# Start-up reordering: pacing of the first weight loads behind the parameter loads, and the place of the parameter-column transpose on the tensor and vector engines

A Trainium2 kernel in raw Bass, reviewed for correctness before it was run.

## The reference

~~~python
import math
import jax, jax.numpy as jnp
from jax import lax
import numpy as np
D_MODEL = 1024
BATCH = 1
SEQ = 256
DEPTH = 2
CONV_WIDTH = D_MODEL // 2
CONV_K = 3
N_HEADS = 8
QK_NOPE_DIM = 64
QK_ROPE_DIM = 32
V_HEAD_DIM = 64
QK_HEAD_DIM = QK_NOPE_DIM + QK_ROPE_DIM
Q_LORA_RANK = 256
KV_LORA_RANK = 128
ROPE_THETA = 10000.0
Q_BLOCK = 128
N_BRANCHES = 2
IN_COLS = 3 * CONV_WIDTH + Q_LORA_RANK + KV_LORA_RANK + QK_ROPE_DIM + N_BRANCHES * D_MODEL
N_EXPERTS = 16
N_GROUPS = 4
EXPERTS_PER_GROUP = N_EXPERTS // N_GROUPS
TOP_K = 2
D_EXPERT = 256
D_SHARED = 256
EPS = 1e-6
kernel_name = "hybrid_conv_mla_grouped_moe_adaln_encoder"
def rmsnorm(x, g):
    xf = x.astype(jnp.float32)
    y = xf * lax.rsqrt(jnp.mean(xf * xf, axis=-1, keepdims=True) + EPS)
    return (y * g.astype(jnp.float32)).astype(x.dtype)
def rope(x, positions):
    half = QK_ROPE_DIM // 2
    inv_freq = ROPE_THETA ** (-jnp.arange(half, dtype=jnp.float32) / half)
    ang = positions.astype(jnp.float32)[..., None] * inv_freq
    cos = jnp.cos(ang)[:, :, None, :]
    sin = jnp.sin(ang)[:, :, None, :]
    xf = x.astype(jnp.float32)
    x1, x2 = xf[..., :half], xf[..., half:]
    out = jnp.concatenate([x1 * cos - x2 * sin, x2 * cos + x1 * sin], axis=-1)
    return out.astype(x.dtype)
def short_conv(u, w):
    pad = CONV_K // 2
    return lax.conv_general_dilated(
        u, w[:, None, :], window_strides=(1,), padding=[(pad, pad)],
        dimension_numbers=('NWC', 'WIO', 'NWC'), feature_group_count=u.shape[-1])
def block_attention(q, k, v):
    b, s, h, dq = q.shape
    nblk = s // Q_BLOCK
    scale = QK_HEAD_DIM ** -0.5
    qb = q.reshape(b, nblk, Q_BLOCK, h, dq).transpose(1, 0, 2, 3, 4)
    def one_block(qblk):
        sc = jnp.einsum('bqhd,bkhd->bhqk', qblk, k).astype(jnp.float32) * scale
        p = jax.nn.softmax(sc, axis=-1)
        return jnp.einsum('bhqk,bkhd->bqhd', p.astype(v.dtype), v)
    o = lax.map(one_block, qb)
    return o.transpose(1, 0, 2, 3, 4).reshape(b, s, h, v.shape[-1])
def mixer(h, positions, w_in, conv_w, g_q_a, w_uq, g_kv_a, w_ukv, g_qn, g_kn,
          w_conv_out, w_attn_out, w_o):
    b, s, _ = h.shape
    sizes = [CONV_WIDTH, CONV_WIDTH, CONV_WIDTH, Q_LORA_RANK, KV_LORA_RANK, QK_ROPE_DIM, D_MODEL]
    splits = [int(i) for i in np.cumsum(sizes)]
    proj = h @ w_in
    cb, cc, cx, cq, ckv, k_pe, ga, gb = jnp.split(proj, splits, axis=-1)
    ya = (cb * short_conv(cc * cx, conv_w)) @ w_conv_out
    q = (rmsnorm(cq, g_q_a) @ w_uq).reshape(b, s, N_HEADS, QK_HEAD_DIM)
    kv = (rmsnorm(ckv, g_kv_a) @ w_ukv).reshape(b, s, N_HEADS, QK_NOPE_DIM + V_HEAD_DIM)
    k_nope, v = kv[..., :QK_NOPE_DIM], kv[..., QK_NOPE_DIM:]
    k = jnp.concatenate(
        [k_nope, jnp.broadcast_to(k_pe[:, :, None, :], (b, s, N_HEADS, QK_ROPE_DIM))], axis=-1)
    q = rmsnorm(q, g_qn)
    k = rmsnorm(k, g_kn)
    q = jnp.concatenate([q[..., :QK_NOPE_DIM], rope(q[..., QK_NOPE_DIM:], positions)], axis=-1)
    k = jnp.concatenate([k[..., :QK_NOPE_DIM], rope(k[..., QK_NOPE_DIM:], positions)], axis=-1)
    o = block_attention(q, k, v).reshape(b, s, N_HEADS * V_HEAD_DIM)
    yb = o @ w_attn_out
    merged = jax.nn.sigmoid(ga) * ya + jax.nn.sigmoid(gb) * yb
    return merged @ w_o
def moe(h, w_router, b_router, w_e_gate, w_e_up, w_e_down, w_s_gate, w_s_up, w_s_down):
    scores = jax.nn.sigmoid(jnp.einsum('bsd,de->bse', h, w_router).astype(jnp.float32))
    biased = scores + b_router.astype(jnp.float32)
    grouped = biased.reshape(biased.shape[:-1] + (N_GROUPS, EXPERTS_PER_GROUP))
    group_score = lax.top_k(grouped, TOP_K)[0].sum(axis=-1)
    sel_group = jnp.argmax(group_score, axis=-1)
    expert_group = jnp.arange(N_EXPERTS) // EXPERTS_PER_GROUP
    masked = jnp.where(expert_group == sel_group[..., None], biased, -jnp.inf)
    _, idx = lax.top_k(masked, TOP_K)
    sel = jnp.take_along_axis(scores, idx, axis=-1)
    wts = sel / jnp.sum(sel, axis=-1, keepdims=True)
    combine = jnp.sum(jax.nn.one_hot(idx, N_EXPERTS, dtype=jnp.float32) * wts[..., None], axis=-2)
    a = jax.nn.silu(jnp.einsum('bsd,edf->bsef', h, w_e_gate)) * jnp.einsum('bsd,edf->bsef', h, w_e_up)
    a = a * combine.astype(h.dtype)[..., None]
    routed = jnp.einsum('bsef,efd->bsd', a, w_e_down)
    shared = (jax.nn.silu(h @ w_s_gate) * (h @ w_s_up)) @ w_s_down
    return routed + shared
def setup_inputs(seed: int = 0) -> dict:
    key = jax.random.key(seed)
    ks = jax.random.split(key, 32)
    f32 = jnp.float32
    def nrm(k, shape, fan_in, mult=1.0):
        return jax.random.normal(k, shape, f32) * (mult * fan_in ** -0.5)
    def gain(k, shape):
        return 1.0 + 0.02 * jax.random.normal(k, shape, f32)
    x = jax.random.normal(ks[0], (BATCH, SEQ, D_MODEL), f32)
    c = jax.random.normal(ks[1], (BATCH, D_MODEL), f32)
    offset = jax.random.randint(ks[2], (BATCH, 1), 0, SEQ, dtype=jnp.int32)
    positions = jnp.broadcast_to(jnp.arange(SEQ, dtype=jnp.int32)[None, :], (BATCH, SEQ)) + offset
    L = DEPTH
    return {
        'x': x,
        'c': c,
        'positions': positions,
        'w_ada': nrm(ks[3], (L, D_MODEL, 6 * D_MODEL), D_MODEL, 0.5),
        'b_ada': 0.01 * jax.random.normal(ks[4], (L, 6 * D_MODEL), f32),
        'g_mix': gain(ks[5], (L, D_MODEL)),
        'g_ffn': gain(ks[6], (L, D_MODEL)),
        'w_in': nrm(ks[7], (L, D_MODEL, IN_COLS), D_MODEL),
        'conv_w': nrm(ks[8], (L, CONV_K, CONV_WIDTH), CONV_K),
        'g_q_a': gain(ks[9], (L, Q_LORA_RANK)),
        'w_uq': nrm(ks[10], (L, Q_LORA_RANK, N_HEADS * QK_HEAD_DIM), Q_LORA_RANK),
        'g_kv_a': gain(ks[11], (L, KV_LORA_RANK)),
        'w_ukv': nrm(ks[12], (L, KV_LORA_RANK, N_HEADS * (QK_NOPE_DIM + V_HEAD_DIM)), KV_LORA_RANK),
        'g_qn': gain(ks[13], (L, QK_HEAD_DIM)),
        'g_kn': gain(ks[14], (L, QK_HEAD_DIM)),
        'w_conv_out': nrm(ks[15], (L, CONV_WIDTH, D_MODEL), CONV_WIDTH),
        'w_attn_out': nrm(ks[16], (L, N_HEADS * V_HEAD_DIM, D_MODEL), N_HEADS * V_HEAD_DIM),
        'w_o': nrm(ks[17], (L, D_MODEL, D_MODEL), D_MODEL),
        'w_router': nrm(ks[18], (D_MODEL, N_EXPERTS), D_MODEL),
        'b_router': 0.01 * jax.random.normal(ks[19], (N_EXPERTS,), f32),
        'w_e_gate': nrm(ks[20], (L, N_EXPERTS, D_MODEL, D_EXPERT), D_MODEL),
        'w_e_up': nrm(ks[21], (L, N_EXPERTS, D_MODEL, D_EXPERT), D_MODEL),
        'w_e_down': nrm(ks[22], (L, N_EXPERTS, D_EXPERT, D_MODEL), D_EXPERT),
        'w_s_gate': nrm(ks[23], (L, D_MODEL, D_SHARED), D_MODEL),
        'w_s_up': nrm(ks[24], (L, D_MODEL, D_SHARED), D_MODEL),
        'w_s_down': nrm(ks[25], (L, D_SHARED, D_MODEL), D_SHARED),
    }
def reference(x, c, positions, w_ada, b_ada, g_mix, g_ffn, w_in, conv_w, g_q_a, w_uq,
              g_kv_a, w_ukv, g_qn, g_kn, w_conv_out, w_attn_out, w_o, w_router, b_router,
              w_e_gate, w_e_up, w_e_down, w_s_gate, w_s_up, w_s_down):
    for l in range(DEPTH):
        mod = jax.nn.silu(c) @ w_ada[l] + b_ada[l]
        sh1, sc1, gt1, sh2, sc2, gt2 = jnp.split(mod[:, None, :], 6, axis=-1)
        h = rmsnorm(x, g_mix[l]) * (1 + sc1) + sh1
        x = x + gt1 * mixer(h, positions, w_in[l], conv_w[l], g_q_a[l], w_uq[l], g_kv_a[l],
                            w_ukv[l], g_qn[l], g_kn[l], w_conv_out[l], w_attn_out[l], w_o[l])
        h = rmsnorm(x, g_ffn[l]) * (1 + sc2) + sh2
        x = x + gt2 * moe(h, w_router, b_router, w_e_gate[l], w_e_up[l], w_e_down[l],
                          w_s_gate[l], w_s_up[l], w_s_down[l])
    return x
_drawn_inputs = setup_inputs
def setup_inputs(seed=0):
    import zlib
    import numpy as np
    out = dict(_drawn_inputs(seed))
    spreads = {}
    factors = {'g_q_a': 8.0, 'g_kv_a': 5.121, 'g_qn': 8.0, 'g_kn': 8.0}
    for name, (base, spread) in spreads.items():
        noise = np.random.default_rng([zlib.crc32(name.encode()), seed]).standard_normal(out[name].shape)
        drawn = base * np.exp(spread * noise) if base else spread * noise
        out[name] = __import__('jax').numpy.asarray(drawn.astype(out[name].dtype))
    for name, factor in factors.items():
        out[name] = (out[name] * factor).astype(out[name].dtype)
    return out
~~~

## The kernel before

This version passed the check below.

Parts that the change does not touch are left out, as marked.

~~~python
from contextlib import ExitStack
import numpy as np
import concourse.bass as bass
from concourse import mybir
from concourse.alu_op_type import AluOpType as ALU
ACT = mybir.ActivationFunctionType
AX = mybir.AxisListType
F32 = mybir.dt.float32
BF16 = mybir.dt.bfloat16
I32 = mybir.dt.int32
P = 128
EPS = 1e-6
ROPE_THETA = 10000.0
BANK = 512
SLOTS = 64
CHUNK = 4096
RING = 5
class Signal:
    def __init__(self, sem, per_layer=1):
        self.sem, self.per_layer = sem, per_layer
    def __call__(self, layer, n=1):
        return self.sem, layer * self.per_layer + n
def trunk(nc, x, c, positions, w_ada, b_ada, g_mix, g_ffn, w_in, conv_w, g_q_a, w_uq, g_kv_a, w_ukv,
          g_qn, g_kn, w_conv_out, w_attn_out, w_o, w_router, b_router, w_e_gate, w_e_up, w_e_down,
          w_s_gate, w_s_up, w_s_down, out):
    _, S, D = x.shape
    L = w_in.shape[0]
    CW = w_conv_out.shape[1]
    QR, KR = w_uq.shape[1], w_ukv.shape[1]
    E, F = w_e_gate.shape[1], w_e_gate.shape[3]
    DH = g_qn.shape[1]
    NH = w_uq.shape[2] // DH
    VD = w_attn_out.shape[1] // NH
    ND = w_ukv.shape[2] // NH - VD
    RD = DH - ND
    HALF = RD // 2
    GRP = 4
    EPG = E // GRP
    T = S // P
    C = D // P
    NB = CW // P
    LAT = QR + KR + RD
    QB = QR // P
    PAIRS = E // 2
    GROUPS = S // SLOTS
    EXTRAS = 8
    assert 2 * S // SLOTS <= EXTRAS
    ITERS = EXTRAS // 2
    SCALE = DH ** -0.5
    FC = F // P
    UNITS = 22
    F_LOADED = 6 * 16
# ... lines 53 to 57 left out
    with ExitStack() as ctx:
        def sb(name, shape, dt=F32):
            return ctx.enter_context(nc.sbuf_tensor(name, shape, dt))
        def signal(name, per_layer=1):
            return Signal(ctx.enter_context(nc.semaphore(name)), per_layer)
# ... lines 63 to 83 left out
        NPRM = 2 * C + QB + 1 + 3 * NB
        cols = sb("cols", [P, L * NPRM])
        c_act = sb("c_act", [P, C, 32])
        c_tmp = sb("c_tmp", [P, 2, C])
# ... lines 88 to 154 left out
        NF = E * (GROUPS - 1)
        LEAD = 32
# ... lines 157 to 166 left out
        psum = ctx.enter_context(nc.psum_tensor("psum", [P, 8, BANK], F32))
# ... lines 168 to 170 left out
        c_psum = signal("c_column_in_psum")
        params_loaded = signal("params_loaded")
        bias_loaded = [signal(f"ada_bias{i}_loaded") for i in range(2)]
        latw_loaded = signal("latw_loaded")
# ... lines 175 to 177 left out
        vconsts = signal("vector_consts_ready")
        cols_psum = signal("param_columns_in_psum")
        cols_ready = signal("param_columns_ready")
        c_tanh = signal("c_tanh_ready")
        c_ready = signal("c_act_ready")
        angles_ready = signal("angles_ready")
        rope_ready = signal("cos_sin_ready")
# ... lines 185 to 327 left out
        def loaded(key):
            n = number[key]
            return slot_loaded[n % RING].sem, 16 * len(pieces_before(n))
        def pieces_before(n):
            return [q for i in range(n % RING, n + 1, RING) for q in chunks[i][0]]
        PRM = {}
        at = 0
        for l in range(L):
            for name, n in (("g_mix", C), ("g_ffn", C), ("g_q_a", QB), ("g_kv_a", 1), ("conv", 3 * NB)):
                PRM[name, l] = at
                at += n
        NROWS = at
        def col(name, l, i, n=1):
            return cols[:, PRM[name, l] + i:PRM[name, l] + i + n]
        sc_of = lambda l, which: mod_cols[:, l % 2, 0, C:2 * C] if which == 0 else mod_cols[:, l % 2, 2, 0:C]
        sh_of = lambda l, which: mod_cols[:, l % 2, 0, 0:C] if which == 0 else mod_cols[:, l % 2, 1, C:2 * C]
        block = ctx.enter_context(nc.Block())
        @block.sync
        def _(sp):
            sp.wait_ge(c_loaded.sem, 16)
            def load_pair(l, j):
                slots = [ring[:, number["extra", l, k] % RING, :] for k in range(3)]
                for k in range(2):
                    e = sp.value_load(extra_expert[0:1, bass.ds(2 * j + k, 1)], min_val=0, max_val=E - 1)
                    dst = slots[k].rearrange("p (c n) -> p c n", c=C)
                    for at, w in ((0, w_e_gate), (F, w_e_up)):
                        sp.dma_start(dst[:, :, at:at + F], w[l, bass.ds(e, 1)].rearrange("e (c p) n -> p (e c) n", p=P)) \
                            .then_inc(x_loaded_w.sem, 16)
                    dst = slots[2].rearrange("p (k n) -> p k n", k=2 * FC)
                    sp.dma_start(dst[:, k * FC:(k + 1) * FC, :],
                                 w_e_down[l, bass.ds(e, 1)].rearrange("e (c p) n -> p (e c) n", p=P)) \
                        .then_inc(x_loaded_w.sem, 16)
            def load_first_extras(l):
                for k in range(3):
                    sp.wait_ge(*chunks[number["extra", l, k] - RING][1])
                sp.wait_ge(*extras_ready(l))
                listed = sp.value_load(n_extras[0:1, 0:1], min_val=0, max_val=EXTRAS)
                with sp.If(listed > 0):
                    load_pair(l, 0)
                return listed
            def load_further_extras(l, listed):
                before = sp.value_load(passes_before[0:1, 0:1], min_val=0, max_val=L * ITERS)
                with sp.Fori(1, ITERS) as j:
                    with sp.If(listed > 2 * j):
                        sp.wait_ge(x_free.sem, j + before + 1)
                        load_pair(l, j)
            for n, (pieces, _) in enumerate(chunks):
                for l in range(L):
                    if n == number["extra", l, 0]:
                        listed = load_first_extras(l)
                    if n == number["extra", l, 2] + RING - 2:
                        load_further_extras(l, listed)
                if n >= RING and pieces:
                    sp.wait_ge(*chunks[n - RING][1])
                for rows, a, at, src in pieces:
                    width = src.shape[2]
                    dst = ring[:, n % RING, :].rearrange("p (k n) -> p k n", k=rows)[:, a:a + src.shape[1], at:at + width]
                    sp.dma_start(dst, src).then_inc(slot_loaded[n % RING].sem, 16)
                if n == 0:
                    sp.dma_start(x_sb[:, :, :], x[0].rearrange("(t p) d -> p t d", p=P)).then_inc(x_loaded.sem, 16)
                    sp.wait_ge(params_loaded.sem, 16 * (7 * L + 2 + T))
                for l in range(L):
                    if n == number["cc", l]:
                        if l:
                            sp.wait_ge(*up_psum(l - 1, 2 * T))
                        sp.dma_start(uq_sb, w_uq[l].rearrange("(c p) n -> p c n", p=P)).then_inc(latw_loaded.sem, 16)
                        sp.dma_start(ukv_sb, w_ukv[l]).then_inc(latw_loaded.sem, 16)
                    if n == number["shared", l]:
                        if l:
                            sp.wait_ge(*s_down_psum(l - 1))
                        sp.dma_start(sdown_sb[:, :, :], w_s_down[l].rearrange("(c p) n -> p c n", p=P)) \
                            .then_inc(sdown_loaded.sem, 16)
            load_further_extras(L - 1, listed)
            sp.wait_ge(*moe_added(L - 1))
            sp.dma_start(out[0].rearrange("(t p) d -> p t d", p=P), x_sb[:, :, :]).then_inc(out_stored.sem, 16)
            sp.wait_ge(out_stored.sem, 16)
        @block.gpsimd
        def _(gp):
            step = [0]
            def link(ins):
                step[0] += 1
                ins.then_inc(pool.sem, 1)
                gp.wait_ge(pool.sem, step[0])
            link(gp.memset(ident[:, :], 0.0))
            gp.affine_select(out=ident[:, :], in_=ident[:, :], compare_op=ALU.not_equal, fill=1.0, base=0,
                             pattern=[[-1, P]], channel_multiplier=1).then_inc(consts.sem, 1)
            link(gp.memset(tri[:, :], 1.0))
            gp.affine_select(out=tri[:, :], in_=tri[:, :], compare_op=ALU.is_gt, fill=0.0, base=0,
                             pattern=[[1, P]], channel_multiplier=-1).then_inc(consts.sem, 1)
            gp.memset(ones[:, :], 1.0).then_inc(consts.sem, 1)
            gp.iota(ids_i, pattern=[[1, SLOTS]], base=-2 * S, channel_multiplier=0).then_inc(consts.sem, 1)
            gp.iota(count_i, pattern=[[1, E + 1]], base=0, channel_multiplier=0).then_inc(consts.sem, 1)
            gp.memset(minus_half[:, :], -0.5).then_inc(consts.sem, 1)
            gp.wait_ge(*consts(0, 6))
            def power(l, n, width):
                gp.wait_ge(*ms_ready(l, n))
                gp.tensor_tensor(rstd[:, 0:width], mean_sq[:, 0:width], minus_half[:, 0:width], ALU.pow) \
                    .then_inc(rstd_ready.sem, 1)
                gp.wait_ge(*rstd_ready(l, n))
            def gates(l, which):
                gp.wait_ge(*ada_row_ready(0, 3 * l + 2 + which))
                if l:
                    gp.wait_ge(*(mix_added if which == 0 else moe_added)(l - 1))
                first = 0 if which == 0 else 2
                for j in range(2):
                    q = 32 * (first + j)
                    ins = gp.partition_broadcast(gate_rows[:, which, j * BANK:(j + 1) * BANK], ada_row[q:q + 1, :], P)
                    if j == 0:
                        link(ins)
                ins.then_inc(gate_ready.sem, 1)
                gp.wait_ge(*gate_ready(l, which + 1))
            for l in range(L):
                power(l, 1, T)
                power(l, 2, 2 * T)
                power(l, 3, 2 * NH)
                power(l, 4, 2 * NH)
                gates(l, 0)
                gates(l, 1)
                power(l, 5, T)
        @block.scalar
        def _(act):
# ... lines 449 to 458 left out
            for l in range(L):
                for name, src in (("g_mix", g_mix[l]), ("g_ffn", g_ffn[l]), ("g_q_a", g_q_a[l]), ("g_kv_a", g_kv_a[l])):
                    a = PRM[name, l]
                    n = src.shape[0] // P
                    act.dma_start(rows[a:a + n, :], src.rearrange("(c p) -> c p", p=P)).then_inc(params_loaded.sem, 16)
                a = PRM["conv", l]
                act.dma_start(rows[a:a + 3 * NB, :], conv_w[l].rearrange("k (c p) -> (k c) p", p=P)) \
                    .then_inc(params_loaded.sem, 16)
                act.dma_start(head_gain[:, l, 0, :], g_qn[l].partition_broadcast(P)).then_inc(params_loaded.sem, 16)
                act.dma_start(head_gain[:, l, 1, :], g_kn[l].partition_broadcast(P)).then_inc(params_loaded.sem, 16)
            act.dma_start(b_router_sb[:, :], b_router.partition_broadcast(P)).then_inc(params_loaded.sem, 16)
            act.dma_start(router_sb[:, :, :], w_router.rearrange("(c p) e -> p c e", p=P)) \
                .then_inc(params_loaded.sem, 16)
            for t in range(T):
                act.dma_start(pos_i[:, t:t + 1], positions[0, t * P:(t + 1) * P].rearrange("(p o) -> p o", o=1)) \
                    .then_inc(params_loaded.sem, 16)
            def mod_columns(s, bank):
                act.wait_ge(*ada_turned(0, s + 1))
# ... lines 477 to 620 left out
                    act.wait_ge(*combT_psum(l, b + 1))
                    nc.scalar.activation(combT[:, 2 * b:2 * b + 2, :].rearrange("p j s -> p (j s)"),
                                         psum[:, 4 + b, :], ACT.Identity).then_inc(combT_act.sem, 1)
                def copy_y(i):
                    act.wait_ge(*down_psum(l, 2 * i + 1))
                    nc.scalar.activation(y[:, 0:BANK], psum[:, 7, :], ACT.Identity).then_inc(y_act.sem, 1)
                for i in range(PAIRS + 1):
                    if i < PAIRS:
                        act.wait_ge(*gu_psum(l, 2 * i + 2))
                        nc.scalar.activation(e_tanh[:, i % 2, :], psum[:, 4 + i % 2, 0:F], ACT.Tanh, scale=0.5) \
                            .then_inc(tanh_ready.sem, 1)
                    if i >= 1:
                        act.wait_ge(*aT_psum(l, i))
                        nc.scalar.activation(aT.rearrange("p c s -> p (c s)"), psum[:, 6, 0:FC * P], ACT.Identity) \
                            .then_inc(aT_ready.sem, 1)
                        copy_y(i - 1)
                act.wait_ge(*extras_ready(l))
                listed = act.value_load(n_extras[0:1, 0:1], min_val=0, max_val=EXTRAS)
                before = act.value_load(passes_before[0:1, 0:1], min_val=0, max_val=L * ITERS)
                with act.Fori(0, ITERS) as j:
                    with act.If(listed > 2 * j):
                        act.wait_ge(x_gathered.sem, j + before + 1)
                        for q in range(0, C, 2):
                            ins = nc.scalar.activation(hE[:, q, 0:2, :].rearrange("p e s -> p (e s)"),
                                                       psum[:, 4 + q % 2, (q // 2) * P:(q // 2 + 1) * P],
                                                       ACT.Identity, bias=sh_of(l, 1)[:, q:q + 1],
                                                       scale=gain[:, l % 2, 1, q:q + 1])
                        ins.then_inc(x_tokens_act.sem, 1)
                        act.wait_ge(x_turned.sem, j + before + 1)
                        nc.scalar.activation(combT[:, 0, :], psum[:, 6, 0:S], ACT.Identity)
                        act.wait_ge(x_gu.sem, j + before + 1)
                        nc.scalar.activation(e_tanh[:, 0, :], psum[:, 7, 0:F], ACT.Tanh, scale=0.5) \
                            .then_inc(x_tanh.sem, 1)
                        act.wait_ge(x_aT_psum.sem, j + before + 1)
                        nc.scalar.activation(aT.rearrange("p c s -> p (c s)"), psum[:, 6, 0:FC * P],
                                             ACT.Identity).then_inc(x_aT.sem, 1)
                        act.wait_ge(x_down.sem, j + before + 1)
                        nc.scalar.activation(y[:, 0:BANK], psum[:, 4, :], ACT.Identity).then_inc(x_y_act.sem, 1)
        @block.vector
        def _(ve):
            step = [0]
            def link(ins):
                step[0] += 1
                ins.then_inc(dve.sem, 1)
                ve.wait_ge(dve.sem, step[0])
            for i in range(HALF):
                nc.vector.memset(freq[:, i:i + 1], float(np.float32(ROPE_THETA ** (-i / HALF))))
            nc.vector.memset(passes_f[:, :], 0.0)
            link(nc.vector.memset(lower[:, :, :], 0.0))
            for i in range(1, GRP):
                ins = nc.vector.memset(lower[:, i, 0:i], 1.0)
            link(ins)
            ve.wait_ge(*consts(0, 6))
            nc.vector.tensor_copy(slot_id[:, :], ids_i)
            link(nc.vector.tensor_copy(count_up[:, :], count_i))
            ve.wait_ge(*c_tanh(0))
            link(nc.vector.scalar_tensor_tensor(out=c_tmp[:, 1, :], in0=c_tmp[:, 0, :], scalar=1.0,
                                                in1=psum[:, 5, 0:C], op0=ALU.add, op1=ALU.mult))
            nc.vector.tensor_scalar(c_act[:, :, :], c_tmp[:, 1, :].unsqueeze(2).broadcast_to([P, C, 32]), 0.5, None,
                                    ALU.mult).then_inc(c_ready.sem, 1)
            ve.wait_ge(*cols_psum(0))
            nc.vector.tensor_copy(cols[:, 0:NROWS], psum[:, 6, 0:NROWS]).then_inc(cols_ready.sem, 1)
            ve.wait_ge(*cols_ready(0))
            link(nc.vector.tensor_copy(pos_f[:, :], pos_i[:, :]))
            two_pi = 2 * np.pi
            part1 = 6.28125
            part2 = float(round((two_pi - part1) * 2 ** 20)) / 2 ** 20
            part3 = float(np.float32(two_pi - part1 - part2))
            turn = 1.5 * 2.0 ** 23
            for t in range(T):
                for k in range(2):
                    ins = nc.vector.tensor_scalar(angle[:, 0, t, k, :], freq[:, :], pos_f[:, t:t + 1], None, ALU.mult)
            link(ins)
            link(nc.vector.tensor_scalar(angle[:, 1, :, 0, :], angle[:, 0, :, 0, :], 1 / two_pi, 0.25, ALU.mult, ALU.add))
            link(nc.vector.tensor_scalar(angle[:, 1, :, 1, :], angle[:, 0, :, 1, :], 1 / two_pi, None, ALU.mult))
            link(nc.vector.tensor_scalar(angle[:, 2], angle[:, 1], turn, None, ALU.add))
            link(nc.vector.tensor_scalar(angle[:, 1], angle[:, 2], -turn, None, ALU.add))
            for q in (part1, part2, part3):
                link(nc.vector.scalar_tensor_tensor(out=angle[:, 0], in0=angle[:, 1], scalar=-q, in1=angle[:, 0],
                                                    op0=ALU.mult, op1=ALU.add))
            link(nc.vector.tensor_scalar(angle[:, 0, :, 0, :], angle[:, 0, :, 0, :], float(np.pi / 2), None, ALU.add))
            limit = float(np.nextafter(np.float32(np.pi), np.float32(0)))
            nc.vector.tensor_scalar(angle[:, 0], angle[:, 0], limit, -limit, ALU.min, ALU.max) \
                .then_inc(angles_ready.sem, 1)
            def mean_squares(l, n, outs):
                for k, (dst, src, width) in enumerate(outs):
                    ins = nc.vector.tensor_scalar(dst, src, 1.0 / width, EPS, ALU.mult, ALU.add)
                ins.then_inc(ms_ready.sem, 1)
                ve.wait_ge(*rstd_ready(l, n))
            def norm_x(l, which):
                ve.wait_ge(*x_squares(l, which + 1))
                mean_squares(l, 5 if which else 1, [(mean_sq[:, 0:T], sumsq[:, :, 0], D)])
                for t in range(T):
                    ins = nc.vector.tensor_scalar(xn[:, t, :], x_sb[:, t, :], rstd[:, t:t + 1], None, ALU.mult)
                ins.then_inc(xn_ready.sem, 1)
            def add_bias(s, bank):
                ve.wait_ge(*ada_sums(0, 4 * s + 4))
                ve.wait_ge(bias_loaded[s % 2].sem, 64 * (s // 2 + 1))
                if s:
                    ve.wait_ge(*ada_turned(0, s))
                    if s % 3 == 0:
                        ve.wait_ge(*gate_ready(s // 3 - 1, 2))
                    elif s % 3 == 2:
                        ve.wait_ge(*gate_ready(s // 3, 1))
                nc.vector.tensor_tensor(ada_row[:, :], psum[:, bank, :], ada_bias[:, s % 2, :], ALU.add) \
                    .then_inc(ada_row_ready.sem, 1)
            def gains(s):
                l, k = divmod(s, 3)
                ve.wait_ge(*mod_ready(0, s + 1))
                which = 0 if k == 0 else 1
                nc.vector.scalar_tensor_tensor(out=gain[:, l % 2, which, :], in0=sc_of(l, which), scalar=1.0,
                                               in1=col("g_ffn" if which else "g_mix", l, 0, C),
                                               op0=ALU.add, op1=ALU.mult).then_inc(gain_ready.sem, 1)
                ve.wait_ge(*gain_ready(l, which + 1))
            def modulate_half(l, which):
                for b in range(2, 4):
                    ve.wait_ge(*xnT_ready(l, 4 * which + b + 1))
                    for k in range(2):
                        q = 2 * b + k
                        ins = nc.vector.tensor_scalar(hT[:, q, :], psum[:, 3 + b, k * S:(k + 1) * S],
                                                      gain[:, l % 2, which, q:q + 1], sh_of(l, which)[:, q:q + 1],
                                                      ALU.mult, ALU.add)
                ins.then_inc(hT_dve.sem, 1)
            norm_x(0, 0)
            add_bias(0, 7)
            gains(0)
            for l in range(L):
                if l:
                    norm_x(l, 0)
                modulate_half(l, 0)
                ve.wait_ge(*lat_squares(l, T))
                mean_squares(l, 2, [(mean_sq[:, 0:T], sumsq[:, :, 0], QR), (mean_sq[:, T:2 * T], sumsq[:, :, 1], KR)])
                for t in range(T):
                    nc.vector.tensor_scalar(lat_n[:, t, 0:QR], psum[:, 2 + t, 0:QR], rstd[:, t:t + 1], None, ALU.mult)
                    nc.vector.tensor_scalar(lat_n[:, t, QR:], psum[:, 2 + t, QR:QR + KR], rstd[:, T + t:T + t + 1],
                                            None, ALU.mult)
                    nc.vector.tensor_copy(qk[:, t, 1, :, ND:],
                                          psum[:, 2 + t, QR + KR:LAT].unsqueeze(1).broadcast_to([P, NH, RD])) \
                        .then_inc(lat_ready.sem, 1)
                nc.vector.memset(u[:, :, 0:1], 0.0)
                nc.vector.memset(u[:, :, S + 1:S + 2], 0.0)
                for j in range(2):
                    ve.wait_ge(*cc_ready(l, j + 1))
                    ve.wait_ge(*unit_psum(l, 2 * j + 2))
                    nc.vector.tensor_tensor(u[:, 2 * j:2 * j + 2, 1:S + 1],
                                            psum[:, 1, :].rearrange("p (c s) -> p c s", c=2),
                                            cc_tmp[:, j, :].rearrange("p (c s) -> p c s", c=2), ALU.mult) \
                        .then_inc(u_ready.sem, 1)
                ve.wait_ge(*u_ready(l, 2))
                for k in range(3):
                    for m in range(NB):
                        w = col("conv", l, k * NB + m)
                        if k == 0:
                            ins = nc.vector.tensor_scalar(yc[:, m, :], u[:, m, 0:S], w, None, ALU.mult)
                        else:
                            ins = nc.vector.scalar_tensor_tensor(out=yc[:, m, :], in0=u[:, m, k:k + S], scalar=w,
                                                                 in1=yc[:, m, :], op0=ALU.mult, op1=ALU.add)
                    link(ins)
                for j in range(2):
                    ve.wait_ge(*unit_psum(l, 5 + j))
                    nc.vector.tensor_tensor(yc[:, 2 * j:2 * j + 2, :], psum[:, j, :].rearrange("p (c s) -> p c s", c=2),
                                            yc[:, 2 * j:2 * j + 2, :], ALU.mult).then_inc(conv_ready.sem, 1)
                for t in range(T):
                    ve.wait_ge(*qk_squares(l, t + 1))
                    link(nc.vector.tensor_reduce(rstd[:, :], sq[:, :, :], AX.X, ALU.add))
                    mean_squares(l, 3 + t, [(mean_sq[:, :], rstd[:, :], DH)])
                    flat = qk[:, t].rearrange("p a h d -> p (a h) d")
                    link(nc.vector.tensor_tensor(flat, flat, rstd[:, :].unsqueeze(2).broadcast_to([P, 2 * NH, DH]),
                                                 ALU.mult))
                    for a in range(2):
                        ins = nc.vector.tensor_tensor(qk[:, t, a], qk[:, t, a],
                                                      head_gain[:, l, a, :].unsqueeze(1).broadcast_to([P, NH, DH]),
                                                      ALU.mult)
                    link(ins)
                    if l == 0 and t == 0:
                        ve.wait_ge(*rope_ready(0))
                    x1, x2 = flat[:, :, ND:ND + HALF], flat[:, :, ND + HALF:]
                    cos, sin = (cos_sin[:, t, k, :].unsqueeze(1).broadcast_to([P, 2 * NH, HALF]) for k in range(2))
                    tmp = [rot_tmp[:, k] for k in range(4)]
                    for dst, a, b in ((tmp[0], x1, cos), (tmp[1], x2, sin), (tmp[2], x2, cos), (tmp[3], x1, sin)):
                        ins = nc.vector.tensor_tensor(dst, a, b, ALU.mult)
                    link(ins)
                    nc.vector.tensor_tensor(x1, tmp[0], tmp[1], ALU.subtract)
                    nc.vector.tensor_tensor(x2, tmp[2], tmp[3], ALU.add).then_inc(qk_ready.sem, 1)
                def gate_a(j):
# ... lines 806 to 865 left out
                R = lambda k: r_small[:, k, :]
# ... lines 867 to 1021 left out
                                                       in1=psum[:, 7, F:2 * F], op0=ALU.mult, op1=ALU.mult) \
                            .then_inc(x_act.sem, 1)
                        ve.wait_ge(x_down.sem, j + before + 1)
                        nc.vector.tensor_copy(y[:, BANK:], psum[:, 5, :]).then_inc(x_y_dve.sem, 1)
                ve.wait_ge(*moe_psum(l))
                add_gated(1, moe_psum, [(t, h) for t in range(T) for h in range(2)], moe_added)
        @block.tensor
        def _(pe):
            def turn(dst, src):
                return nc.tensor.transpose(dst, src, ident[0:src.shape[0], 0:src.shape[0]])
            def ada_products(s, bank, parts=range(4)):
                for i in parts:
                    pe.wait_ge(*loaded(("ada", s, i)))
                    w = slot(("ada", s, i), 2)
                    for k in range(2):
                        q = 2 * i + k
                        for j in range(4):
                            ins = nc.tensor.matmul(psum[32 * j:32 * j + 32, bank, :], c_act[:, q, :],
                                                   w[:, k, j * BANK:(j + 1) * BANK], start=q == 0, stop=q == C - 1)
                    ins.then_inc(ada_sums.sem, 1)
            def ada_turn(s, bank):
                pe.wait_ge(*ada_row_ready(0, s + 1))
                for b in range(4):
                    ins = turn(psum[:, bank, b * P:(b + 1) * P], ada_row[:, b * P:(b + 1) * P])
                ins.then_inc(ada_turned.sem, 1)
            def turn_x(l, which):
                pe.wait_ge(*xn_ready(l, which + 1))
                for b in range(4):
                    for k in range(2):
                        for t in range(T):
                            q = 2 * b + k
                            ins = turn(psum[:, 3 + b, k * S + t * P:k * S + (t + 1) * P], xn[:, t, q * P:(q + 1) * P])
                    ins.then_inc(xnT_ready.sem, 1)
            def unit(l, n, w, src, k, a):
                b = n % 2
                if n >= 2:
                    pe.wait_ge(*bank_emptied(l, n))
                for m in range(2):
                    for q in range(k):
                        ins = nc.tensor.matmul(psum[:, b, m * S:(m + 1) * S], w[:, q, a + m * P:a + (m + 1) * P],
                                               src[:, q, :], start=q == 0, stop=q == k - 1)
                ins.then_inc(unit_psum.sem, 1)
            def bank_emptied(l, n):
                p = n - 2
                if p in (0, 2):
                    return cc_ready(l, p // 2 + 1)
                if p in (1, 3):
                    return u_ready(l, p // 2 + 1)
                if p in (4, 5):
                    return conv_ready(l, p - 3)
                if p < 10:
                    return ya_ready(l, p - 5)
                if p < 14:
                    return ga_tanh(l, p - 9)
                if p < 18:
                    return gb_tanh(l, p - 13)
                return yb_gated(l, p - 17)
            pe.wait_ge(*consts(0, 6))
            pe.wait_ge(c_loaded.sem, 16)
            turn(psum[:, 5, 0:C], c_rows).then_inc(c_psum.sem, 1)
            pe.wait_ge(params_loaded.sem, 16 * (7 * L + 2 + T))
            turn(psum[:, 6, 0:NROWS], rows[0:NROWS, :]).then_inc(cols_psum.sem, 1)
            pe.wait_ge(*c_ready(0))
            ada_products(0, 7)
            ada_turn(0, 7)
            for l in range(L):
                turn_x(l, 0)
                pe.wait_ge(*hT_act(l, 1))
                pe.wait_ge(*hT_dve(l, 1))
                pe.wait_ge(*loaded(("lat", l)))
                w = slot(("lat", l), C)
                for t in range(T):
                    for q in range(C):
                        ins = nc.tensor.matmul(psum[:, 2 + t, 0:LAT], hT[:, q, t * P:(t + 1) * P], w[:, q, 0:LAT],
                                               start=q == 0, stop=q == C - 1)
                    ins.then_inc(lat_psum.sem, 1)
                def conv_unit(n, key, a):
                    pe.wait_ge(*loaded((key, l)))
                    unit(l, n, slot((key, l), C), hT, C, a)
                conv_unit(0, "cc", 0)
                conv_unit(1, "cx", 0)
                for t in range(T):
                    pe.wait_ge(*lat_ready(l, t + 1))
                    for b in range(QB + 1):
                        ins = turn(psum[:, 4 + t, b * P:(b + 1) * P], lat_n[:, t, b * P:(b + 1) * P])
                    ins.then_inc(latT_psum.sem, 1)
                conv_unit(2, "cc", S)
                conv_unit(3, "cx", S)
                def up_q(t, bank):
                    for a, n in ((0, BANK), (BANK, NH * DH - BANK)):
                        for q in range(QB):
                            ins = nc.tensor.matmul(psum[:, bank + a // BANK, 0:n], latT[:, q, t * P:(t + 1) * P],
                                                   uq_sb[:, q, a:a + n], start=q == 0, stop=q == QB - 1)
                    ins.then_inc(up_psum.sem, 1)
                def up_kv(t, bank):
                    for a in range(2):
                        ins = nc.tensor.matmul(psum[:, bank + a, :], latT[:, QB, t * P:(t + 1) * P],
                                               ukv_sb[:, a * BANK:(a + 1) * BANK], start=True, stop=True)
                    ins.then_inc(up_psum.sem, 1)
                pe.wait_ge(*latT_ready(l, T))
                pe.wait_ge(latw_loaded.sem, 32 * (l + 1))
                up_q(0, 2)
                up_kv(0, 4)
                up_q(1, 6)
                conv_unit(4, "cb", 0)
                pe.wait_ge(*qkv_copied(l, 1))
                up_kv(1, 2)
                conv_unit(5, "cb", S)
                pe.wait_ge(*loaded(("conv", l)))
                pe.wait_ge(*conv_ready(l, 2))
                for j in range(4):
                    unit(l, 6 + j, slot(("conv", l), NB), yc, NB, j * S)
                def gate_unit(n):
                    key = ("ga%d" if n < 14 else "gb%d") % ((n - 10) % 4 // 2)
                    pe.wait_ge(*loaded((key, l)))
                    unit(l, n, slot((key, l), C), hT, C, (n % 2) * S)
                def turn_qk(h):
                    if h:
                        pe.wait_ge(*qkT_ready(l, h))
                    for a in range(2):
                        for t in range(T):
                            ins = turn(psum[0:DH, 2, a * S + t * P:a * S + (t + 1) * P], qk[:, t, a, h, :])
                    ins.then_inc(qkT_psum.sem, 1)
                def turn_probs(h):
# ... lines 1146 to 1166 left out
                for h in range(NH):
# ... lines 1168 to 1179 left out
                    if h < 4:
                        ada_products(3 * l + 1, 3, [h])
                    elif h == 4:
                        ada_turn(3 * l + 1, 3)
                    else:
                        if h == 5:
                            pe.wait_ge(*mod_ready(0, 3 * l + 2))
                        ada_products(3 * l + 2, 3, [h - 5] if h < 7 else [2, 3])
                    turn_probs(h)
                    if h:
# ... lines 1190 to 1206 left out
                if l + 1 < L:
                    ada_products(3 * l + 3, 7)
                turn_x(l, 1)
                if l + 1 < L:
# ... lines 1211 to 1378 left out
_INS = ["x", "c", "positions", "w_ada", "b_ada", "g_mix", "g_ffn", "w_in", "conv_w", "g_q_a", "w_uq", "g_kv_a",
        "w_ukv", "g_qn", "g_kn", "w_conv_out", "w_attn_out", "w_o", "w_router", "b_router", "w_e_gate", "w_e_up",
        "w_e_down", "w_s_gate", "w_s_up", "w_s_down"]
def kernel(**inputs):
# ... lines 1383 to 1386 left out
    for name in _INS:
        a = np.ascontiguousarray(inputs[name])
        arrays[f"in_{name}"] = a
        args.append(nc.dram_tensor(f"in_{name}", a.shape, mybir.dt.from_np(a.dtype), kind="ExternalInput").ap())
    shape = arrays["in_x"].shape
    args.append(nc.dram_tensor("out_0", shape, F32, kind="ExternalOutput").ap())
# ... lines 1393 to 1396 left out
~~~

## The change

The change shortens the start of the kernel. The sync engine no longer holds all weight chunks after the first until every small parameter load has landed. It lets chunk 1 go once half of the parameter count has arrived, and the rest after the full count. The tensor engine runs the first adaLN products before it transposes the parameter rows, and the vector engine builds the rotary angles and normalises x before it copies the parameter columns out of PSUM.

~~~diff
--- before.py
+++ after.py
@@ -384,9 +384,10 @@
                     dst = ring[:, n % RING, :].rearrange("p (k n) -> p k n", k=rows)[:, a:a + src.shape[1], at:at + width]
                     sp.dma_start(dst, src).then_inc(slot_loaded[n % RING].sem, 16)
                 if n == 0:
                     sp.dma_start(x_sb[:, :, :], x[0].rearrange("(t p) d -> p t d", p=P)).then_inc(x_loaded.sem, 16)
-                    sp.wait_ge(params_loaded.sem, 16 * (7 * L + 2 + T))
+                if n < 2:
+                    sp.wait_ge(params_loaded.sem, 16 * (7 * L + 2 + T) * (n + 1) // 2)
                 for l in range(L):
                     if n == number["cc", l]:
                         if l:
                             sp.wait_ge(*up_psum(l - 1, 2 * T))
@@ -677,11 +678,9 @@
             link(nc.vector.scalar_tensor_tensor(out=c_tmp[:, 1, :], in0=c_tmp[:, 0, :], scalar=1.0,
                                                 in1=psum[:, 5, 0:C], op0=ALU.add, op1=ALU.mult))
             nc.vector.tensor_scalar(c_act[:, :, :], c_tmp[:, 1, :].unsqueeze(2).broadcast_to([P, C, 32]), 0.5, None,
                                     ALU.mult).then_inc(c_ready.sem, 1)
-            ve.wait_ge(*cols_psum(0))
-            nc.vector.tensor_copy(cols[:, 0:NROWS], psum[:, 6, 0:NROWS]).then_inc(cols_ready.sem, 1)
-            ve.wait_ge(*cols_ready(0))
+            ve.wait_ge(params_loaded.sem, 16 * (7 * L + 2 + T))
             link(nc.vector.tensor_copy(pos_f[:, :], pos_i[:, :]))
             two_pi = 2 * np.pi
             part1 = 6.28125
             part2 = float(round((two_pi - part1) * 2 ** 20)) / 2 ** 20
@@ -741,8 +740,11 @@
                                                       gain[:, l % 2, which, q:q + 1], sh_of(l, which)[:, q:q + 1],
                                                       ALU.mult, ALU.add)
                 ins.then_inc(hT_dve.sem, 1)
             norm_x(0, 0)
+            ve.wait_ge(*cols_psum(0))
+            nc.vector.tensor_copy(cols[:, 0:NROWS], psum[:, 6, 0:NROWS]).then_inc(cols_ready.sem, 1)
+            ve.wait_ge(*cols_ready(0))
             add_bias(0, 7)
             gains(0)
             for l in range(L):
                 if l:
@@ -1078,12 +1080,12 @@
                 return yb_gated(l, p - 17)
             pe.wait_ge(*consts(0, 6))
             pe.wait_ge(c_loaded.sem, 16)
             turn(psum[:, 5, 0:C], c_rows).then_inc(c_psum.sem, 1)
+            pe.wait_ge(*c_ready(0))
+            ada_products(0, 7)
             pe.wait_ge(params_loaded.sem, 16 * (7 * L + 2 + T))
             turn(psum[:, 6, 0:NROWS], rows[0:NROWS, :]).then_inc(cols_psum.sem, 1)
-            pe.wait_ge(*c_ready(0))
-            ada_products(0, 7)
             ada_turn(0, 7)
             for l in range(L):
                 turn_x(l, 0)
                 pe.wait_ge(*hT_act(l, 1))
~~~

## The check

The check is the build for the chip, then a run in the instruction-level simulator with its race detector on. The run must end, and the outputs must be finite and agree with the reference within bounds. The ways it can end:

A. it passes
B. a data race: two accesses to the same memory (SBUF, PSUM or DRAM) that nothing orders, a PSUM bank conflict among them
C. a semaphore race: a wait that different increments can meet, or an increment or clear that is not ordered with a wait and can change what the wait sees
D. deadlock or hang: instructions wait on each other for ever, whether the build finds the cycle, the simulator stops, or the run times out
E. NaN or inf turns up in an output or on the way
F. wrong values: finite, but they differ from the reference by more than the check allows
G. a read of memory that was never written or still holds another tile's data, or an access out of bounds
H. the build refuses the kernel: no space, an operand or instruction that the hardware rules do not allow, or a check of the builder such as low-precision accumulation
I. the chip stops the program with an error

## The review, before the run

**`params_loaded` counts.** The scalar queue issues seven parameter loads per layer, two router loads and T position loads. With L = 2 and T = 2 that is 18 DMAs, each adding 16, for a total of 288. The new wait `16 * (7 * L + 2 + T) * (n + 1) // 2` evaluates to 144 at n = 0 and 288 at n = 1. Both values are reachable, so neither wait hangs.

**The wait for 144.** None of the 18 DMAs is seen to wait for another, so all can be in flight together on one semaphore. The value 144 is nine times 16, but nothing fixes which nine loads supply it. The Trainium skill's DMA page says completion is not FIFO per issuing engine, and that a count shared by DMAs in flight can fill from later ones. Issue order on the scalar queue therefore does not make the ninth load the one that meets the wait.

The other half of the increments are unordered with this wait. Before the change, every visible wait on `params_loaded` asked for the whole 288, which only all 18 together can meet.

The rest of the file keeps to that discipline. `slot_loaded[n % RING]` has one semaphore per ring slot and is waited on for all pieces so far. `bias_loaded` has one semaphore per buffer, and `latw_loaded` is waited on at `32 * (l + 1)`.

No data hangs on the wait for 144, because it only paces the sync queue. A semaphore check sees only the ambiguous wait, not the purpose. This is the place that deserves the least trust.

**Position and parameter reads.** The vector engine now has its own `ve.wait_ge(params_loaded.sem, 16 * (7 * L + 2 + T))` before it reads `pos_i`. That is the full count, so it also covers its later reads of `head_gain` and `b_router_sb`. The tensor engine keeps its full wait before `turn(psum[:, 6, 0:NROWS], rows[0:NROWS, :])`. Safe.

**Bank 6.** The row transpose writes it and the vector copy into `cols` reads it, ordered by `cols_psum`. The next write is in `turn_x(0, 0)`, with b = 3. It comes after `ada_turn(0, 7)`, which waits for `ada_row_ready`. That signal comes from `add_bias(0, 7)`, issued after `ve.wait_ge(*cols_ready(0))`. The copy has finished by then. Safe.

**Banks 5 and 7.** Bank 5 is read for `c_tmp` before `c_ready`, and the tensor engine waits for `c_ready`. Bank 7 holds the products until `add_bias` reads it after `ada_sums(0, 4)`, and `ada_turn` overwrites it only after `ada_row_ready`. Safe.

**Deadlock.** `ada_products(0, 7)` needs `c_act` and the first ring chunks. These come within the first ring turn, up to whose end the sync engine waits only for `c_loaded` and parameters. The vector engine reaches `c_ready` without needing `cols_psum`.

`norm_x(0, 0)` now precedes the column copy and waits for scalar squares of x and the pool engine's power. Neither needs `cols` by its data. A hidden scalar wait for `cols_ready` ahead of those squares would close a cycle. That code is not shown, but column gains are naturally used later. Small risk.

**Column consumers.** `gains(0)` reads `cols` after the copy and its wait. The scalar modulation uses `gain`, which comes later still. Safe if hidden readers keep their existing waits.

**Values, shapes, build.** The arithmetic and operand shapes are unchanged, and the products keep their start and stop flags. The new wait value is a plain integer. No new NaN, bounds or build risk is visible.

Chances: A 23%, B 3%, C 66%, D 5%, E 0.5%, F 1%, G 1%, H 0.5%, I 0%.

Forecast: C.

## The result

The version failed with a semaphore race.

~~~text
SemaphoreRace: SP (I-56) waits for semaphore $108 params_loaded >= 144, which can be met by Activation (I-674) (incremented it to 16), Activation (I-675) (incremented it to 32), Activation (I-676) (incremented it to 48), Activation (I-677) (incremented it to 64), Activation (I-678) (incremented it to 80), Activation (I-679) (incremented it to 96), Activation (I-680) (incremented it to 112), Activation (I-681) (incremented it to 128), Activation (I-682) (incremented it to 144) and also by Activation (I-683) (incremented it to 160), Activation (I-684) (incremented it to 176), Activation (I-685) (incremented it to 192), Activation (I-686) (incremented it to 208), Activation (I-687) (incremented it to 224), Activation (I-688) (incremented it to 240), Activation (I-689) (incremented it to 256), Activation (I-690) (incremented it to 272), Activation (I-691) (incremented it to 288): on hardware the wait may pass after either.
~~~

## The repair

A later version passed the same check. Against the failing version:

~~~diff
--- before.py
+++ after.py
@@ -379,20 +379,20 @@
                         load_further_extras(l, listed)
                 if n >= RING and pieces:
                     sp.wait_ge(*chunks[n - RING][1])
                 for rows, a, at, src in pieces:
                     width = src.shape[2]
                     dst = ring[:, n % RING, :].rearrange("p (k n) -> p k n", k=rows)[:, a:a + src.shape[1], at:at + width]
                     sp.dma_start(dst, src).then_inc(slot_loaded[n % RING].sem, 16)
                 if n == 0:
                     sp.dma_start(x_sb[:, :, :], x[0].rearrange("(t p) d -> p t d", p=P)).then_inc(x_loaded.sem, 16)
-                if n < 2:
-                    sp.wait_ge(params_loaded.sem, 16 * (7 * L + 2 + T) * (n + 1) // 2)
+                if n == 1:
+                    sp.wait_ge(params_loaded.sem, 16 * (7 * L + 2 + T))
                 for l in range(L):
                     if n == number["cc", l]:
                         if l:
                             sp.wait_ge(*up_psum(l - 1, 2 * T))
                         sp.dma_start(uq_sb, w_uq[l].rearrange("(c p) n -> p c n", p=P)).then_inc(latw_loaded.sem, 16)
                         sp.dma_start(ukv_sb, w_ukv[l]).then_inc(latw_loaded.sem, 16)
                     if n == number["shared", l]:
                         if l:
                             sp.wait_ge(*s_down_psum(l - 1))
~~~

## Why

The fault is in the sync engine's chunk loop:

`if n < 2:`
`sp.wait_ge(params_loaded.sem, 16 * (7 * L + 2 + T) * (n + 1) // 2)`

**The arithmetic.** The tool's message lists 18 increments of 16, ending at 288. The code gives the same: seven loads per layer for two layers make 14, the two router loads make 16, and one position load for each of the two token tiles makes 18. At n = 0 the expression is 16 * 18 * 1 // 2 = 144. At n = 1 it is 288. So the wait for 144 that the tool names is the one at n = 0.

**How the message comes about.** All 18 loads are issued by the scalar queue and add to one semaphore. No printed line makes one of them wait for another. In issue order the first nine, I-674 to I-682, carry the count to 144, and the next nine, I-683 to I-691, carry it on to 288.

The later nine are ordered neither after the sync engine's wait nor after the first nine's completion. Their increments can therefore stand in for those of earlier loads that have not finished. The checker reports both sets as able to meet the wait: "on hardware the wait may pass after either."

A wait for 288 has no such choice, because it needs every increment there is. The version before the change asked for the full count at every printed wait on `params_loaded`, and it passed.

**What the wait protected.** By the printed lines, nothing. At n = 0 it stands after chunk 0 and the load of x have been issued, and before chunk 1 is issued. Chunk 1 goes to an unused ring slot, and its readers wait on `slot_loaded`. The parameters' printed readers wait for the full count: the vector engine before it reads `pos_i`, the tensor engine before it transposes `rows`. The wait for 144 only paced the sync queue.

**The repair.** The lines that matter are `if n == 1:` and the wait for `16 * (7 * L + 2 + T)`. The wait for 144 is gone, and the one at n = 1 keeps the value 288 that it already had. This removes the ambiguous wait itself and does not hide it from the checker. The price is pacing: chunk 1 is now issued straight after chunk 0 and x, while chunk 2 onward is held, as in the failing version, until all parameters have landed. The other lines of that hunk are unchanged context.

**What the repaired run clears.** The printed repair touches nothing else. The later place of the row transpose on the tensor engine, the later copy into `cols`, and the vector engine's new full wait all stand in the version that passed. They had no part in the failure.

**Not settled.** No run shows the failing version's outputs, or how much time either form of pacing saves. Keeping a half-way wait by giving the first nine loads a semaphore of their own would also make the count unambiguous, but this was not run.

## On a chip

The early pass is real on a chip: the Trainium skill's page "DMA: Bandwidth & Descriptors" says that DMAs in flight on one semaphore can fill each other's count, so 144 can be reached with a different nine loads, or before any particular nine have landed. By the printed code the harm would be limited to when chunk 1's load is issued, since no printed read relies on that wait; this was not run on a chip.

## The review in hindsight

The review was right in letter and line. The deciding step was to put numbers into the new expression, find 144 out of a total of 288, and see that "nothing fixes which nine loads supply it."

It also separated two questions that are easily merged. It found that no data depends on the wait, and still held that "A semaphore check sees only the ambiguous wait, not the purpose." Taking the harmless purpose as proof of safety would have led to the wrong letter.

Its closing of banks 5, 6 and 7 agrees with the repaired run, in which the reordering stayed as it was. The small deadlock risk it left open in `norm_x(0, 0)` did not come about: the repaired version keeps that order and passed.

## What to carry to other kernels

When several DMAs in flight add to one semaphore, a wait for part of the total is ambiguous, because a partial count does not say which transfers have landed. Wait for the full count, or give the transfers that matter a semaphore of their own and wait for the full count of that one. When a change edits a wait's threshold, compute it for each trip and compare it with the sum of all increments that may have arrived or be in flight at that point. Do this also for waits that only pace a queue, since the race check here refused one on which no printed read depended.
